# A change to a kernel

A Trainium2 kernel in raw Bass. Each change is traced through the code before it is run; then its result is given, and at the end why.

## The inputs

From the reference program:

~~~python
D_MODEL = 1024
BATCH = 1
SEQ = 512
DEPTH = 1
DEC_BATCH = 8
DEC_SEQ = 16
PAST_LEN = 1024
CHUNK = 64
GM_CHUNK = 128
GM_HEADS = 8
GM_HEAD_DIM = 128
GM_WIDTH = GM_HEADS * GM_HEAD_DIM
SSD_HEADS = 16
SSD_HEAD_DIM = 64
SSD_WIDTH = SSD_HEADS * SSD_HEAD_DIM
SSD_GROUPS = 2
SSD_STATE = 128
CONV_W = 4
CONV_DIM = SSD_WIDTH + 2 * SSD_GROUPS * SSD_STATE
D_MIX = GM_WIDTH + SSD_WIDTH
D_IN_PROJ = 2 * GM_WIDTH + SSD_WIDTH + CONV_DIM + SSD_HEADS
D_FF = 2816
N_MOD = 9
EPS = 1e-6
kernel_name = "hymba_gmlp_ssd_macaron_adaln_stream"
_drawn_inputs = setup_inputs
def setup_inputs(seed: int = 0) -> dict:
    key = jax.random.key(seed)
    ks = jax.random.split(key, 25)
    f32 = jnp.float32
    def nrm(k, shape, s):
        return jax.random.normal(k, shape, f32) * s
    dt0 = jnp.exp(jax.random.uniform(ks[17], (DEPTH, SSD_HEADS), f32, math.log(1e-3), math.log(1e-1)))
    return {
        "x_prompt": nrm(ks[0], (BATCH, SEQ, D_MODEL), 1.0),
        "x_sample": nrm(ks[1], (DEC_BATCH, DEC_SEQ, D_MODEL), 1.0),
        "state_ssm": nrm(ks[2], (DEPTH, DEC_BATCH, SSD_HEADS, SSD_HEAD_DIM, SSD_STATE), 0.1),
        "state_conv": nrm(ks[3], (DEPTH, DEC_BATCH, CONV_W - 1, CONV_DIM), 0.5),
        "c_prompt": nrm(ks[4], (BATCH, D_MODEL), 1.0),
        "c_sample": nrm(ks[5], (DEC_BATCH, D_MODEL), 1.0),
        "w_ada": nrm(ks[6], (DEPTH, D_MODEL, N_MOD * D_MODEL), 0.5 * D_MODEL ** -0.5),
        "b_ada": nrm(ks[7], (DEPTH, N_MOD * D_MODEL), 0.02),
        "norm_g": 1.0 + nrm(ks[8], (DEPTH, 3, D_MODEL), 0.02),
        "ffn_w1": nrm(ks[9], (DEPTH, 2, D_MODEL, 2 * D_FF), D_MODEL ** -0.5),
        "ffn_w2": nrm(ks[10], (DEPTH, 2, D_FF, D_MODEL), D_FF ** -0.5),
        "w_in": nrm(ks[11], (DEPTH, D_MODEL, D_IN_PROJ), D_MODEL ** -0.5),
        "gm_norm_g": 1.0 + nrm(ks[12], (DEPTH, GM_WIDTH), 0.02),
        "gm_ws": nrm(ks[13], (DEPTH, GM_HEADS, GM_CHUNK, GM_CHUNK), GM_CHUNK ** -0.5),
        "gm_b": 1.0 + nrm(ks[14], (DEPTH, GM_HEADS, GM_CHUNK), 0.02),
        "conv_w": nrm(ks[15], (DEPTH, CONV_W, CONV_DIM), CONV_W ** -0.5),
        "conv_b": nrm(ks[16], (DEPTH, CONV_DIM), 0.02),
        "dt_bias": dt0 + jnp.log(-jnp.expm1(-dt0)),
        "a_log": jnp.log(jax.random.uniform(ks[18], (DEPTH, SSD_HEADS), f32, 1.0, 16.0)),
        "d_skip": 1.0 + nrm(ks[19], (DEPTH, SSD_HEADS), 0.1),
        "ssd_norm_g": 1.0 + nrm(ks[20], (DEPTH, SSD_WIDTH), 0.02),
        "w_out": nrm(ks[21], (DEPTH, D_MIX, D_MODEL), D_MIX ** -0.5),
        "final_norm_g": 1.0 + nrm(ks[22], (D_MODEL,), 0.02),
        "w_ada_final": nrm(ks[23], (D_MODEL, 2 * D_MODEL), 0.5 * D_MODEL ** -0.5),
        "b_ada_final": nrm(ks[24], (2 * D_MODEL,), 0.02),
    }
def setup_inputs(seed=0):
    import zlib
    import numpy as np
    out = dict(_drawn_inputs(seed))
    spreads = {}
    factors = {'gm_norm_g': 8.398,
     'gm_b': 46.035,
     'd_skip': 5.295,
     'ssd_norm_g': 32.939,
     'final_norm_g': 2.875,
     'b_ada_final': 2.833}
    for name, (base, spread) in spreads.items():
        noise = np.random.default_rng([zlib.crc32(name.encode()), seed]).standard_normal(out[name].shape)
        drawn = base * np.exp(spread * noise) if base else spread * noise
        out[name] = __import__('jax').numpy.asarray(drawn.astype(out[name].dtype))
    for name, factor in factors.items():
        out[name] = (out[name] * factor).astype(out[name].dtype)
    return out
~~~

## The kernel

This version passes the check below. Parts that the changes do not touch are left out, as marked.

~~~python
from contextlib import ExitStack
import concourse.bass as bass
from concourse import mybir
F32 = mybir.dt.float32
F32R = mybir.dt.float32r
ACT = mybir.ActivationFunctionType
ALU = mybir.AluOpType
AX = mybir.AxisListType
P = 128
D_MODEL = 1024
SEQ = 512
DEC_BATCH = 8
DEC_SEQ = 16
TOK = SEQ + DEC_BATCH * DEC_SEQ
HALF = TOK // 2
BANK = 512
TT = TOK // P
ST = TT - 1
KD = D_MODEL // P
NSTR = 1 + DEC_BATCH
GRP = TOK // DEC_SEQ
D_FF = 2816
FF_TILES = D_FF // P
PARTS = (KD, KD, FF_TILES - 2 * KD)
# ... lines 25 to 31 left out
CONV_DIM = D_MODEL + 2 * SSD_G * NSTATE
CT = CONV_DIM // P
# ... lines 34 to 39 left out
MODT = (N_MOD + 2) * KD
# ... lines 41 to 51 left out
ADA_COLS = 2 * P
ADA_FIRST = 2 * D_MODEL // ADA_COLS
ADA_RING = 4
# ... lines 55 to 63 stand in the diff
                  y_prompt, y_sample, ssm_prompt, conv_prompt, ssm_sample, conv_sample, gm_v_sample):
    top = ExitStack()
    def sb(name, shape, dt=F32, stack=None):
        return (stack or top).enter_context(nc.sbuf_tensor(name, shape, dt))
    def ps(name, cols):
        return top.enter_context(nc.psum_tensor(name, [P, cols], F32))
    def sem(name):
        return top.enter_context(nc.semaphore(name))
    xT = sb("xT", [P, KD * TOK])
    hn_hi = sb("hn_hi", [P, KD * TOK], F32R)
    hn_lo = sb("hn_lo", [P, KD * TOK], F32R)
# ... lines 75 to 77 left out
    modc = sb("modc", [P, MODT, NSTR])
    gate = sb("gate", [P, 3, KD * GRP])
    par = sb("par", [P, N_PAR])
    ident = sb("ident", [P, P])
# ... lines 82 to 84 left out
    after = sb("after", [P, 2, P])
# ... lines 86 to 95 left out
    b_col = sb("b_col", [P, MODT])
    c_f32 = sb("c_f32", [P, KD, QUAD])
    quadsum = sb("quadsum", [P, NSTR])
    vecs = sb("vecs", [P, 3, HEADS])
    reg = ExitStack()
# ... lines 101 to 106 left out
    x_row = [sb(f"x_row{i}", [P, D_MODEL], stack=reg) for i in range(TT)]
    reg.close()
    reg = ExitStack()
    hid_hi = sb("hid_hi", [P, KD * TOK], F32R, reg)
# ... lines 111 to 117 stand in the diff
    ytm = sb("ytm", [P, TT * D_MODEL], stack=reg)
    sub = ExitStack()
# ... lines 120 to 127 left out
    conv_mem = ExitStack()
    tails = sb("tails", [P, CT, TAIL], stack=conv_mem)
# ... lines 130 to 136 stand in the diff
    h0s = [sb(f"h0s{i}", [P, DEC_BATCH, NSTATE], stack=sub) for i in range(H0_RING)]
    h0T = sb("h0T", [P, DEC_BATCH, P], stack=sub)
# ... lines 139 to 157 left out
    reg = ExitStack()
# ... lines 159 to 162 left out
    pB = ps("pB", 2 * BANK)
# ... lines 164 to 169 left out
    c_silu = sem("c_silu")
    c_tr, c_used, quads_done = sem("c_tr"), sem("c_used"), sem("quads_done")
# ... lines 172 to 178 stand in the diff
    w_in_sb = [sem(f"w_in_sb{i}") for i in range(2)]
    whi_done, wlo_done = sem("whi_done"), sem("wlo_done")
    unit_done = sem("unit_done")
# ... lines 182 to 190 left out
    nhi_ready, hn_ready = sem("nhi_ready"), sem("hn_ready")
    st_in, st_tr, st_done = sem("st_in"), sem("st_tr"), sem("st_done")
    dt_tr, dt_z_ready, dt_e_ready = sem("dt_tr"), sem("dt_z_ready"), sem("dt_e_ready")
    pad0_ready = sem("pad0_ready")
# ... lines 195 to 226 left out
    def kxn(w, k, n):
        return w[:, 0:k * n].rearrange("p (k n) -> p k n", n=n)
# ... lines 229 to 235 left out
    def by_group(ap3):
        return ap3.rearrange("p h (g t) -> p h g t", t=DEC_SEQ)
# ... lines 238 to 243 stand in the diff
    hout = [rT[:, 0:BANK], ssum[:, 0:BANK]]
    bblk = btm[:, 0:ST, :].rearrange("p c n -> p (c n)")
# ... lines 246 to 250 left out
    wout = w_out[0].rearrange("(k p) n -> p k n", p=P)
    wada = w_ada[0].rearrange("(k p) n -> p k n", p=P)
    wadaf = w_ada_final.rearrange("(k p) n -> p k n", p=P)
# ... lines 254 to 258 left out
    U_F0 = 0
    U_DT = ffn_units
# ... lines 261 to 263 left out
    U_OG = U_V + 2 * KD
    U_OY = U_OG + KD
    U_F1 = U_OY + KD
    U_END = U_F1 + ffn_units
    acc_h0, acc_h1 = acc[U_V % 2], acc[(U_V + 1) % 2]
    def unit_tiles(n, i=0):
        n += 2 * i if isinstance(i, int) else 0
        for base in (U_F0, U_F1):
            for kh in PARTS:
                base += 2 * kh
                if base <= n < base + KD:
                    return kh
                base += KD
# ... lines 277 to 286 stand in the diff
        def done(self, ins):
            ins.then_inc(self.s, 1)
            self.n += 1
            v = self.n if self.i is None else self.i * self.per + (self.n - self.start * self.per)
            self.eng.wait_ge(self.s, v)
    def repeat(eng, steps, per, start, stop, body):
        if stop - start == 1:
            body(start)
            return
        with eng.Fori(start, stop) as i:
            n0 = steps.n if steps else 0
            if steps:
                steps.i, steps.start, steps.per = i, start, per
            body(i)
            if steps:
                assert steps.n - n0 == per, (steps.n - n0, per)
                steps.n = n0 + per * (stop - start)
# ... lines 304 to 314 stand in the diff
        eng.wait_ge(acc_free[p], (n + 1 - p) // 2)
    LAST_SQUARE = {1: 0, 3: 1, 4: 2}
    ADDED0 = (0, KD, 2 * KD - 1, 3 * KD - 1, 4 * KD - 2)
    def wait(eng, s, v):
        if not isinstance(v, int) or v > 0:
            eng.wait_ge(s, v)
    block = top.enter_context(nc.Block())
    @block.sync
    def _(sp):
        def first_col(col):
            return col if isinstance(col, int) else sp.snap(col)
        def load_unit(n, i, rows, col):
            col = first_col(col)
# ... lines 328 to 364 stand in the diff
                    load_unit(n + d, i, src, i * (2 * P) + (col + d * P))
            return two
        def load_first(m):
            sp.dma_start(kxn(ada_raw[m % ADA_RING], KD, ADA_COLS),
                         wada[:, :, m * ADA_COLS:(m + 1) * ADA_COLS]).then_inc(ada_in[m % ADA_RING], 16)
        sp.dma_start(c_row[0:1, :], c_prompt).then_inc(setup_in, 16)
        sp.dma_start(c_row[1:NSTR, :], c_sample).then_inc(setup_in, 16)
        sp.dma_start(b_row[0:N_MOD * KD, :], b_ada[0].rearrange("(r c) -> r c", c=P)).then_inc(setup_in, 16)
        sp.dma_start(b_row[N_MOD * KD:MODT, :], b_ada_final.rearrange("(r c) -> r c", c=P)).then_inc(setup_in, 16)
        for r, src in ((R_NORM, norm_g[0].rearrange("a (r c) -> (a r) c", c=P)),
# ... lines 375 to 378 left out
            sp.dma_start(p_row[r:r + src.shape[0], :], src).then_inc(setup_in, 16)
        for q, src in enumerate((dt_bias, a_log, d_skip)):
            sp.dma_start(vecs[:, q, :], src[0].partition_broadcast(P)).then_inc(vecs_in, 16)
        for c in range(TT):
            src = x_prompt[0, c * P:(c + 1) * P, :] if c < ST else x_sample.rearrange("b t d -> (b t) d")
            sp.dma_start(x_row[c][:, :], src).then_inc(x_in[c], 16)
        for m in range(ADA_RING):
            load_first(m)
        for m in range(ADA_RING, ADA_FIRST):
            sp.wait_ge(ch_mm, m + 1 - ADA_RING)
# ... lines 389 to 391 left out
        sp.wait_ge(ch_tr, ADA_FIRST)
        sp.wait_ge(xt_tr, TT)
        sp.dma_start(st_row[:, :], state_conv[0].rearrange("b k c -> (b k) c")).then_inc(st_in, 16)
# ... lines 395 to 404 left out
        for d, col in ((0, COL_V), (1, COL_U)):
# ... lines 406 to 417 left out
        def vu(i):
            load_unit(U_V + 2, i, win, i * P + (COL_V + P))
# ... lines 420 to 426 stand in the diff
            cols = slice(f * P, (f + 1) * P)
            sp.dma_start(y_prompt[0].rearrange("(c p) d -> p c d", p=P)[:, :, cols],
                         y_row[:, 0:ST, cols]).then_inc(y_out, 16)
            sp.dma_start(y_sample.rearrange("b t d -> (b t) d")[:, cols], y_row[:, ST, cols]).then_inc(y_out, 16)
        sp.wait_ge(y_out, 2 * 16 * KD)
    @block.gpsimd
    def _(pool):
        st = Steps(pool, pool_step)
        def select(t, pattern, mult, base):
            st.done(nc.gpsimd.affine_select(out=t, in_=t, pattern=pattern, compare_op=ALU.is_ge, fill=0.0,
                                            base=base, channel_multiplier=mult))
        st.done(nc.gpsimd.memset(ident[:, :], 0.0))
        st.done(nc.gpsimd.affine_select(out=ident[:, :], in_=ident[:, :], pattern=[[-1, P]],
                                        compare_op=ALU.not_equal, fill=1.0, base=0, channel_multiplier=1))
# ... lines 441 to 455 left out
        def norm_samples(m, used0, shift, scale):
            pool.wait_ge(rms_mm, m + 1)
            if m != 4:
                nc.gpsimd.memset(ssum[:, :], 0.0).then_inc(ssum_zero, 1)
            pool.wait_ge(mod_ready, (1, 2, 2, 2, 3)[m])
            for f in range(KD):
                t = tms[f % 2]
                if f >= 2:
                    used0(f - 2)
                tv = by_stream(t[:, :])
                per_stream = [modc[:, q + f, 1:NSTR].unsqueeze(2).broadcast_to([P, DEC_BATCH, DEC_SEQ])
                              for q in (scale, shift)]
                st.done(nc.gpsimd.tensor_tensor(out=tv, in0=by_stream(xT[:, f * TOK + SEQ:(f + 1) * TOK]),
                                                in1=per_stream[0], op=ALU.mult))
                if f == 0:
                    pool.wait_ge(rs_ready, m + 1)
# ... lines 472 to 481 stand in the diff
        for q in range(2):
# ... lines 483 to 494 left out
        norm_samples(3, lambda f: pool.wait_ge(hn_ready, 2 * KD + f + 1), 6 * KD, 7 * KD)
        norm_samples(4, lambda f: pool.wait_ge(of_ready, f + 1), 9 * KD, 10 * KD)
    @block.tensor
    def _(pe):
        mm = nc.tensor.matmul
        def unit(n, i, hi, lo, k_ready, ks=None):
            p, kt = n % 2, unit_tiles(n, i)
            wh, wl = kxn(whi[p], kt, P), kxn(wlo[p], kt, P)
            ks = range(kt) if ks is None else ks
            if ks[0] == 0:
                pe.wait_ge(wlo_done, i * 2 + (n + 1))
                wait(pe, acc_free[p], i + n // 2)
            for k in ks:
                k_ready(k)
                for t, (w, a) in enumerate(((wh, hi), (wh, lo), (wl, hi))):
                    for h in range(2):
                        last = mm(acc[p][:, h * BANK:h * BANK + HALF], w[:, k, :],
                                  a[:, k * TOK + h * HALF:k * TOK + (h + 1) * HALF],
                                  start=(k == 0 and t == 0), stop=(k == kt - 1 and t == 2))
            if ks[-1] == kt - 1:
                last.then_inc(unit_done, 1)
        def unit_by_halves(n, i, hi, lo, k_ready):
# ... lines 517 to 519 left out
            wait(pe, acc_free[p], i + n // 2)
# ... lines 521 to 534 left out
        def hn_wait(m):
            return lambda k: pe.wait_ge(hn_ready, m * KD + k + 1)
        def mean_square(m):
            out = acc[0] if m == 0 else pC
            j = LAST_SQUARE.get(m)
            pe.wait_ge(sq_added, ADDED0[m] + KD - (j is not None))
# ... lines 541 to 558 left out
        def to_tokens(out, src, used, v):
            wait(pe, used, v)
# ... lines 561 to 572 left out
        for c in range(TT):
            pe.wait_ge(x_in[c], 16)
            wait(pe, xt_done, c - 1)
            for f in range(KD):
                last = nc.tensor.transpose(acc[c % 2][:, f * P:(f + 1) * P], x_row[c][:, f * P:(f + 1) * P],
                                           ident[:, :])
# ... lines 579 to 595 stand in the diff
                last = mm(ch_cols[bank][:, f * NSTR:(f + 1) * NSTR], row[:, f * P:(f + 1) * P], quadsum[:, :],
                          start=True, stop=True)
            last.then_inc(ch_tr, 1)
# ... lines 599 to 601 left out
        for m in range(ADA_FIRST + 1):
            if m == ADA_FIRST:
                mean_square(0)
            if m < ADA_FIRST:
                wait(pe, ch_row, m - 1)
                first_rows(m)
            if m:
# ... lines 609 to 664 stand in the diff
        def x_pair(i):
            if after_first(i):
                unit(U_X, i, hn_hi, hn_lo, lambda k: None)
# ... lines 668 to 684 left out
        pe.wait_ge(conv_done, CT)
# ... lines 686 to 691 left out
        pe.wait_ge(xcv_ready, CT)
# ... lines 693 to 803 left out
        def mix(h):
            pe.wait_ge(vn_ready, h + 1)
            wait(pe, mix_used, h)
# ... lines 807 to 810 left out
        def vu(i):
# ... lines 812 to 814 left out
            to_tokens(pB, tmp[0], vc_ready, i).then_inc(vt_tr, 1)
# ... lines 816 to 823 left out
        to_tokens(pB, tmp[0], vc_ready, 0).then_inc(vt_tr, 1)
        vu(1)
        repeat(pe, None, 0, 2, KD, vu)
        for d in range(2):
            unit(U_OG + d, 0, gm_hi, gm_lo, lambda k: pe.wait_ge(gm_ready, KD - 1), ks=range(KD - 1))
# ... lines 829 to 840 left out
        def oy(i):
            for d in range(2):
                unit(U_OY + d, i, hn_hi, hn_lo, lambda k: pe.wait_ge(yfm_split, k + 1))
        repeat(pe, None, 0, 0, KD // 2 - 1, oy)
        unit(U_OY + KD - 2, 0, hn_hi, hn_lo, lambda k: None)
# ... lines 846 to 851 stand in the diff
        for f in range(KD):
# ... lines 853 to 857 left out
    def _(act):
        st = Steps(act, act_step)
        A = nc.scalar.activation
        def hi(n, i=0):
# ... lines 862 to 865 left out
            wait(act, unit_done, i * 2 + (n - 1))
            A(whi[p][:, 0:w], wraw[p][:, 0:w], ACT.Copy).then_inc(whi_done, 1)
        def done(n, i=0):
            act.wait_ge(unit_done, i * 2 + (n + 1))
# ... lines 870 to 872 left out
        def copy_r(m):
            act.wait_ge(r_tr, 2 * m + 1)
            A(rT[:, SEQ:TOK], pC[:, SEQ:TOK], ACT.Copy).then_inc(rs_ready, 1)
            act.wait_ge(r_tr, 2 * m + 2)
            A(rT[:, 0:SEQ], pC[:, 0:SEQ], ACT.Copy).then_inc(rinv_ready, 1)
# ... lines 878 to 884 left out
        def norm(m, hn0, shift, dst=None):
            for f in range(KD):
                b = modc[:, shift + f, 0:1]
                if dst is None:
# ... lines 889 to 891 left out
                    A(hn_hi[:, f * TOK + SEQ:(f + 1) * TOK], tms[f % 2][:, :], ACT.Copy).then_inc(nhi_ready, 1)
                else:
                    act.wait_ge(prod_ready, prod0[0] + f + 1)
                    wait(act, of_tr, f - 1)
                    A(dst[f % 2][:, 0:SEQ], tmp[f % 2][:, 0:SEQ], ACT.Identity, bias=b)
                    act.wait_ge(tms_ready, tms0[0] + f + 1)
                    A(dst[f % 2][:, SEQ:TOK], tms[f % 2][:, :], ACT.Copy).then_inc(of_ready, 1)
# ... lines 899 to 907 left out
        A(c_f32[:, :, 0:NSTR], c_cols, ACT.Copy).then_inc(c_used, 1)
        def copy_x(c):
            act.wait_ge(xt_tr, c + 1)
            A(xT[:, :].rearrange("p (f t) -> p f t", t=TOK)[:, :, c * P:(c + 1) * P],
              acc[c % 2][:, :].rearrange("p (f t) -> p f t", t=P), ACT.Copy).then_inc(xt_done, 1)
        def chunk_row(i, m, bank, row):
            act.wait_ge(ch_mm, i + (m + 1))
            A(row[:, :], ch_rows[bank], ACT.Copy).then_inc(ch_row, 1)
# ... lines 916 to 918 left out
        def first_square(f):
            wait(act, sq_added, f - 1)
            A(tmp[f % 2][:, :], tile(xT, f), ACT.Square).then_inc(sq_ready, 1)
        def first_row(m):
            wait(act, ch_tr, m - 1)
# ... lines 924 to 930 left out
        hi(U_F0)
        rms_root(0)
# ... lines 933 to 971 stand in the diff
                        elif last:
                            act.wait_ge(x_ready, i * 2 + (x0[0] + d + 1))
                            act.wait_ge(sq_added, i * 2 + (squares + d))
                            A(sq[:, :], tile(xT, i * 2 + d), ACT.Square).then_inc(sq_ready, 1)
                if part == 2:
# ... lines 977 to 982 stand in the diff
        norm(0, 0, 0)
        ffn(U_F0, 0, KD)
        rms_root(1)
        hi(U_DT + 1)
# ... lines 987 to 997 stand in the diff
            st.done(A(dt_e[:, :], dt_e[:, :], ACT.Exp, scale=-1.0))
            A(dt_e[:, :], dt_e[:, :], ACT.Ln, bias=1.0).then_inc(dt_e_ready, 1)
        def xbc(n, i, j):
# ... lines 1001 to 1003 left out
            wait(act, conv_done, i * 2 + (j - 1))
            A(xpad[b][:, 3:3 + HALF], acc[p][:, 0:HALF], ACT.Copy)
            A(xpad[b][:, 3 + HALF:PAD_P], acc[p][:, BANK:BANK + SEQ - HALF], ACT.Copy)
            A(by_stream(xpad[b][:, PAD_P:PAD], PAD_S)[:, :, 3:PAD_S],
              by_stream(acc[p][:, BANK + SEQ - HALF:BANK + HALF]), ACT.Copy).then_inc(acc_free[p], 1)
# ... lines 1009 to 1012 left out
            if j < XT_:
                dst = tmp[b]
                wait(act, conv_tr, i * 2 + (j - 1))
# ... lines 1016 to 1020 left out
        def conv_out(i, j):
# ... lines 1022 to 1026 left out
            A(dst, pB[:, 0:TOK].rearrange("p (c n) -> p c n", c=TT), ACT.Copy).then_inc(conv_tr_used, 1)
# ... lines 1028 to 1079 left out
        def vu(i):
# ... lines 1081 to 1091 left out
            wait(act, vt_tr, i)
# ... lines 1093 to 1111 left out
        for f in range(KD):
            act.wait_ge(yp_ready, f + 1)
            A(tile(hn_hi, f), tmp[f % 2][:, :], ACT.Copy).then_inc(yhi_ready, 1)
# ... lines 1115 to 1118 left out
        for f in range(KD):
            if f:
                hi(U_OY + f + 1)
            wait(act, sq_added, ADDED0[3] + f)
# ... lines 1123 to 1127 left out
        x0[0] += KD
        rms_root(3)
# ... lines 1130 to 1135 stand in the diff
        act.wait_ge(mod_ready, 3)
        norm(4, 0, 9 * KD, y_fm)
    @block.vector
    def _(dve):
        V = nc.vector
        st = Steps(dve, dve_step)
# ... lines 1142 to 1148 left out
        def done(n, i=0):
            dve.wait_ge(unit_done, i * 2 + (n + 1))
# ... lines 1151 to 1181 left out
        def add_square(k, square=sq):
            dve.wait_ge(sq_ready, k + 1)
            V.tensor_tensor(out=ssum[:, :], in0=ssum[:, :], in1=square[:, :], op=ALU.add).then_inc(sq_added, 1)
# ... lines 1185 to 1187 left out
        def norm(m, shift, scale, to_hn=True):
# ... lines 1189 to 1194 left out
            for f in range(KD):
                if f == 1 and to_hn:
                    dve.wait_ge(ssum_zero, (1, 2, 0, 3)[m])
                if f + 1 < KD:
                    if f >= 1:
                        dve.wait_ge(*((hn_ready, nhi0[0] + f) if to_hn else (of_ready, f)))
# ... lines 1201 to 1209 left out
                V.tensor_tensor(out=hn_lo[:, b:c], in0=tms[f % 2][:, :], in1=hn_hi[:, b:c].bitcast(F32),
                                op=ALU.subtract).then_inc(hn_ready, 1)
# ... lines 1212 to 1214 left out
        V.tensor_copy(b_col[:, :], pB[:, BANK:BANK + MODT])
        st.done(V.tensor_copy(par[:, :], pB[:, BANK + P:BANK + P + N_PAR]))
# ... lines 1217 to 1222 stand in the diff
            V.tensor_tensor(out=modc[:, bass.ds(i * 2 + 2 * m, 2), :],
                            in0=ch_cols[bank].rearrange("p (f c) -> p f c", c=NSTR), in1=b, op=ALU.add
                            ).then_inc(ch_sum, 1)
        for m in range(1, ADA_FIRST, 2):
# ... lines 1227 to 1242 left out
        def spread_gate(q, factor):
            v = modc[:, (3 * q + 2) * KD:(3 * q + 3) * KD, :]
            g = gate[:, q, :].rearrange("p (f g) -> p f g", f=KD)
            V.tensor_scalar(out=g[:, :, 0:GRP - DEC_BATCH],
                            in0=v[:, :, 0:1].broadcast_to([P, KD, GRP - DEC_BATCH]),
                            scalar1=factor, scalar2=None, op0=ALU.mult)
            st.done(V.tensor_scalar(out=g[:, :, GRP - DEC_BATCH:GRP], in0=v[:, :, 1:NSTR],
                                    scalar1=factor, scalar2=None, op0=ALU.mult))
        dve.wait_ge(ch_sum, ADA_FIRST)
        norm_scale(R_NORM, KD).then_inc(mod_ready, 1)
        def ffn(u0, q, t0, sq0):
            first_one = u0 == U_F0
# ... lines 1255 to 1261 stand in the diff
                    done(n + 1, i)
                    evacuated(dve, n, i)
                    wait(dve, hid_ready, i + h0)
                    V.tensor_tensor(out=split2(hidp[:, :]), in0=split2(silg[:, :]), in1=halves(acc[(n + 1) % 2]),
                                    op=ALU.mult).then_inc(acc_free[(n + 1) % 2], 1)
# ... lines 1267 to 1297 stand in the diff
                            continue
                        lo(n + d + 1, i)
# ... lines 1300 to 1308 stand in the diff
        ffn(U_F0, 0, 0, KD)
# ... lines 1310 to 1315 stand in the diff
            V.tensor_copy(by_stream(xpad[b][:, PAD_P:PAD], PAD_S)[:, :, 0:3],
                          stT[:, bass.ds(i * 2 + j, 1), :].rearrange("p a (b k) -> p (a b) k", k=3))
            evacuated(dve, n, i)
            t = tails[:, bass.ds(i * 2 + j, 1), :].rearrange("p a r -> p (a r)")
# ... lines 1320 to 1322 left out
            wait(dve, xcv_ready, i * 2 + j)
# ... lines 1324 to 1343 left out
        for j in range(XT_, CT):
            if j == DT_AT:
                dve.wait_ge(dt_tr, 1)
                V.tensor_tensor(out=by_tile(dt_z),
                                in0=pC[:, 0:TT * 32].rearrange("p (c h) -> p c h", h=32)[:, :, 16:32],
                                in1=per_head[0], op=ALU.add).then_inc(dt_z_ready, 1)
# ... lines 1350 to 1362 left out
        def make_wd(s):
            c, g, h0, x = parts(s)
# ... lines 1365 to 1368 left out
        def make_xdt(s):
            c, g, h0, x = parts(s)
# ... lines 1371 to 1373 left out
        def make_g(s):
            c, g, h0, x = parts(s)
# ... lines 1376 to 1383 left out
        def add_before(s):
            c, g, h0, x = parts(s)
# ... lines 1386 to 1389 left out
        def add_within(s):
            c, g, h0, x = parts(s)
# ... lines 1392 to 1399 left out
        for a, b, src in ((0, n_p, pB[:, :]), (n_p, TT * SSD_G, pC[:, BANK:BANK + SSD_G * P])):
# ... lines 1401 to 1404 left out
        for s in range(ST * SSD_G):
            c, g, h0, x = parts(s)
# ... lines 1407 to 1488 left out
        for kind, src in enumerate((pB, pC)):
# ... lines 1490 to 1607 left out
~~~

## The check

Each version is built for the chip and then run in the instruction-level simulator with its race detector on. The run must end, and the outputs must be finite and agree with the reference within bounds. A version can fail by a data race, a semaphore race, a deadlock, NaN or inf, wrong values, a read of memory that it has not written, or a refusal by the build. The simulator fills memory that was never written with NaN and refuses most reads of bytes that still belong to an earlier tile.

## Change 1, to the kernel above

~~~diff
--- before.py
+++ after.py
@@ -55,9 +55,8 @@
 QUAD = 32
 ADA_MAIN = N_MOD * D_MODEL // ADA_COLS
 ADA_ALL = (N_MOD + 2) * D_MODEL // ADA_COLS
-CH_PAIR = (ADA_FIRST, ADA_FIRST + PARTS[0] + KD // 2, ADA_FIRST + PARTS[0] + PARTS[1] + KD)
-CH_DOWN = (CH_PAIR[0] + PARTS[0], CH_PAIR[1] + PARTS[1])
-CH_LAST = ADA_MAIN - CH_PAIR[2]
+QUADS = (ADA_ALL - ADA_FIRST) // 4
+Q_GAP = (6, 7)
 def trunk_program(nc, x_prompt, x_sample, state_ssm, state_conv, c_prompt, c_sample, w_ada, b_ada, norm_g,
                   ffn_w1, ffn_w2, w_in, gm_norm_g, gm_ws, gm_b, conv_w, conv_b, dt_bias, a_log, d_skip,
                   ssd_norm_g, w_out, final_norm_g, w_ada_final, b_ada_final,
@@ -111,7 +110,7 @@
     hid_lo = sb("hid_lo", [P, KD * TOK], F32R, reg)
     silg = sb("silg", [P, TOK], stack=reg)
     hidp = sb("hidp", [P, TOK], stack=reg)
-    sraw = sb("sraw", [P, KD * ADA_COLS], stack=reg)
+    sraw = [sb(f"sraw{j}", [P, KD * ADA_COLS], stack=reg) for j in range(4)]
     srow = sb("srow", [P, ADA_COLS], stack=reg)
     reg.close()
     reg = ExitStack()
@@ -130,7 +129,7 @@
     tail_row = sb("tail_row", [TAIL, CONV_DIM], stack=conv_mem)
     xpad = [sb(f"xpad{i}", [P, PAD], stack=conv_mem) for i in range(2)]
     cacc = sb("cacc", [P, PAD], stack=conv_mem)
-    sb("st_above_ffn", [P, 4480], stack=conv_mem)
+    sb("st_above_ffn", [P, 6880], stack=conv_mem)
     stT = sb("stT", [P, CT, TAIL - 3], stack=conv_mem)
     st_row = sb("st_row", [TAIL - 3, CONV_DIM], stack=conv_mem)
     conv_mem.close()
@@ -172,7 +171,8 @@
     par_tr = sem("par_tr")
     xt_tr, xt_done = sem("xt_tr"), sem("xt_done")
     ada_in = [sem(f"ada_in{i}") for i in range(ADA_RING)]
-    s_in = sem("s_in")
+    s_in = [sem(f"s_in{j}") for j in range(4)]
+    q_mm, q_row, q_tr, q_sum = sem("q_mm"), sem("q_row"), sem("q_tr"), sem("q_sum")
     ch_mm, ch_row, ch_tr, ch_sum = (
         sem("ch_mm"), sem("ch_row"), sem("ch_tr"), sem("ch_sum"))
     mod_ready = sem("mod_ready")
@@ -238,6 +238,7 @@
     def by_stream(ap, n=DEC_SEQ):
         return ap.rearrange("p (b t) -> p b t", t=n)
     ch_rows = [pC[:, i * BANK:i * BANK + ADA_COLS] for i in range(2)]
+    q_rows, q_cols = pB[:, 0:ADA_COLS], pB[:, BANK:BANK + 2 * P]
     ch_cols = [pB[:, i * BANK:i * BANK + 2 * NSTR] for i in range(2)]
     xdt, xds = sq[:, 0:HG * HDIM], xadd[:, 0:HG * HDIM]
     yt1, yt2 = tmp[0][:, 0:HG * HDIM], tmp[1][:, 0:HG * HDIM]
@@ -277,10 +278,10 @@
         return KD
     def part_unit(u0, part):
         return u0 + sum(2 * kh + KD for kh in PARTS[:part])
-    def chunks_of(u0, part):
-        if u0 == U_F0:
-            return (CH_LAST if part == 2 else PARTS[part]), CH_PAIR[part]
-        return (PARTS[0], ADA_MAIN) if part == 0 else (0, None)
+    QUAD_ROWS = {(U_F0, 0): {3: 0, 7: 1}, (U_F0, 1): {3: 3, 7: 4}, (U_F1, 0): {4: 8}}
+    QUAD_COLS = {(U_F0, 0): {4: 0}, (U_F0, 1): {0: 2, 4: 3}, (U_F0, 2): {0: 5}, (U_F1, 0): {1: 7, 5: 8}}
+    DOWN_ROWS = {(U_F0, 0): 2, (U_F0, 1): 5}
+    DOWN_COLS = {(U_F0, 0): 1, (U_F0, 1): 4}
     class Steps:
         def __init__(self, eng, s):
             self.eng, self.s, self.n, self.i, self.start, self.per = eng, s, 0, None, 0, 0
@@ -304,11 +305,18 @@
                 steps.i = None
     def after_first(i):
         return not isinstance(i, int) or i > 0
-    def repeat_peeled(eng, stop, body, n):
-        peel = n in (U_F0, U_F1)
-        if peel:
-            body(0)
-        repeat(eng, None, 0, int(peel), stop, body)
+    def pairs_of(eng, u0, part, body, rows_done, last_alone):
+        kh, rows = PARTS[part], QUAD_ROWS.get((u0, part), {})
+        alone = set(QUAD_COLS.get((u0, part), {})) | ({0} if part == 0 else set()) | ({kh - 1} if last_alone else set())
+        i = 0
+        while i < kh:
+            stop = i + 1
+            while i not in alone and stop < kh and stop not in alone and stop - 1 not in rows:
+                stop += 1
+            repeat(eng, None, 0, i, stop, body)
+            i = stop
+            if i - 1 in rows:
+                rows_done(rows[i - 1])
     def evacuated(eng, n, i=0):
         eng.wait_ge(acc_free[n % 2], i + (n // 2 + 1))
     def all_evacuated(eng, p, n):
@@ -328,37 +336,37 @@
             wait(sp, wlo_done, n - 1 + i * 2)
             k = unit_tiles(n, i)
             sp.dma_start(kxn(wraw[n % 2], k, P), rows[:, :, bass.ds(col, P)]).then_inc(w_in_sb[n % 2], 16)
-        def load_chunk(i, m, src, m0):
-            col = first_col(i * ADA_COLS + (m - m0) * ADA_COLS)
-            wait(sp, ch_mm, i + m)
-            sp.dma_start(kxn(sraw, KD, ADA_COLS), src[:, :, bass.ds(col, ADA_COLS)]).then_inc(s_in, 16)
+        def load_chunk(m):
+            src, c = (wada, m) if m < ADA_MAIN else (wadaf, m - ADA_MAIN)
+            j, quad = m % 4, (m - ADA_FIRST) // 4
+            wait(sp, q_mm, quad)
+            sp.dma_start(kxn(sraw[j], KD, ADA_COLS), src[:, :, c * ADA_COLS:(c + 1) * ADA_COLS]).then_inc(s_in[j], 16)
         def load_ffn(u0, a):
+            m = ADA_FIRST if u0 == U_F0 else ADA_FIRST + 4 * QUADS - 4
             for part, kh in enumerate(PARTS):
                 n, h0 = part_unit(u0, part), PART0[part]
-                def pair(i, n=n, h0=h0, part=part, chunk=None, src=wada, m0=0):
+                def pair(i, n=n, h0=h0, part=part):
                     if not isinstance(i, int) or n + i > U_F0:
                         load_unit(n, i, w1[a], i * P + h0 * P)
                         load_unit(n + 1, i, w1[a], i * P + (D_FF + h0 * P))
-                    if chunk is not None:
-                        load_chunk(i, chunk, src, m0)
-                have = 0
-                if u0 == U_F0:
-                    have = CH_LAST if part == 2 else kh
-                    if part == 0:
-                        pair(0, chunk=CH_PAIR[0])
-                    repeat(sp, None, 0, int(part == 0), have, lambda i: pair(i, chunk=CH_PAIR[part]))
-                elif part == 0:
-                    have = kh
-                    repeat(sp, None, 0, 0, kh, lambda i: pair(i, chunk=ADA_MAIN, src=wadaf, m0=ADA_MAIN))
+                have = (8, 8, 4)[part] if u0 == U_F0 else (4, 0, 0)[part]
+                for i in range(have):
+                    pair(i)
+                    load_chunk(m)
+                    m += 1
                 if have < kh:
                     repeat(sp, None, 0, have, kh, pair)
                 n += 2 * kh
                 def down(i, n=n, h0=h0, kh=kh, part=part):
                     for d in range(2):
                         load_unit(n + d, i, w2[a, :, h0:h0 + kh, :], i * (2 * P) + d * P)
-                    if u0 == U_F0 and part < 2:
-                        load_chunk(i, CH_DOWN[part], wada, 0)
-                repeat(sp, None, 0, 0, KD // 2, down)
+                if u0 == U_F0 and part < 2:
+                    for i in range(KD // 2):
+                        down(i)
+                        load_chunk(m)
+                        m += 1
+                else:
+                    repeat(sp, None, 0, 0, KD // 2, down)
         def load_two(n, src, col):
             def two(i):
                 for d in range(2):
@@ -420,7 +428,11 @@
             load_unit(U_V + 3, i, win, i * P + (COL_U + P))
         repeat(sp, None, 0, 0, KD - 1, vu)
         repeat(sp, None, 0, 0, KD // 2, load_two(U_OG, wout[:, 0:KD, :], 0))
-        repeat(sp, None, 0, 0, KD // 2, load_two(U_OY, wout[:, KD:2 * KD, :], 0))
+        for i in range(KD // 2):
+            load_two(U_OY, wout[:, KD:2 * KD, :], 0)(i)
+            if i == 0:
+                sp.wait_ge(unit_done, U_OY)
+            load_chunk(ADA_FIRST + 4 * Q_GAP[1] + i)
         load_ffn(U_F1, 1)
         for f in range(KD):
             sp.wait_ge(of_done, f + 1)
@@ -472,10 +484,10 @@
                 st.done(nc.gpsimd.tensor_tensor(out=t[:, :], in0=t[:, :], in1=rT[:, SEQ:TOK], op=ALU.mult))
                 nc.gpsimd.tensor_tensor(out=tv, in0=tv, in1=per_stream[1], op=ALU.add).then_inc(tms_ready, 1)
         norm_samples(0, lambda f: pool.wait_ge(hn_ready, f + 1), 0, KD)
-        pool.wait_ge(unit_done, U_DT)
+        norm_samples(1, lambda f: pool.wait_ge(hn_ready, KD + f + 1), 3 * KD, 4 * KD)
+        pool.wait_ge(q_mm, Q_GAP[0] + 1)
         for i in range(2):
             nc.gpsimd.memset(xpad[i][:, 0:CONV_W - 1], 0.0).then_inc(pad0_ready, 1)
-        norm_samples(1, lambda f: pool.wait_ge(hn_ready, KD + f + 1), 3 * KD, 4 * KD)
         pool.wait_ge(tail_done, 1)
         pool.dma_start(conv_prompt[0, 0], tail_row[0:CONV_W - 1, :]).then_inc(tail_out, 16)
         pool.dma_start(conv_sample[0].rearrange("b k c -> (b k) c"), tail_row[CONV_W - 1:TAIL, :]).then_inc(tail_out, 16)
@@ -579,17 +591,30 @@
             last.then_inc(xt_tr, 1)
         pe.wait_ge(c_used, 1)
         pe.wait_ge(quads_done, 1)
+        def quad_rows(quad):
+            for j in range(4):
+                pe.wait_ge(s_in[j], 16 * (quad + 1))
+            if quad == 0:
+                pe.wait_ge(ch_sum, ADA_FIRST)
+            else:
+                pe.wait_ge(q_row, quad)
+            for k in range(KD):
+                for j in range(4):
+                    last = mm(q_rows[j * QUAD:(j + 1) * QUAD, :], c_f32[:, k, :], kxn(sraw[j], KD, ADA_COLS)[:, k, :],
+                              start=(k == 0), stop=(k == KD - 1))
+            last.then_inc(q_mm, 1)
+        def quad_cols(quad):
+            pe.wait_ge(q_row, quad + 1)
+            wait(pe, q_sum, quad)
+            for t in range(2):
+                last = nc.tensor.transpose(q_cols[:, t * P:(t + 1) * P], srow[:, t * P:(t + 1) * P], ident[:, :])
+            last.then_inc(q_tr, 1)
         def cond_rows(bank, raw):
             for k in range(KD):
                 q = k % (P // QUAD)
                 last = mm(ch_rows[bank][q * QUAD:(q + 1) * QUAD, :], c_f32[:, k, :], kxn(raw, KD, ADA_COLS)[:, k, :],
                           start=(k < P // QUAD), stop=(k >= KD - P // QUAD))
             last.then_inc(ch_mm, 1)
-        def chunk_rows(i, m, bank):
-            pe.wait_ge(s_in, i * 16 + 16 * (m - ADA_FIRST + 1))
-            if isinstance(i, int) and m == ADA_FIRST:
-                pe.wait_ge(ch_row, m)
-            cond_rows(bank, sraw)
         def chunk_cols(i, m, bank, row):
             pe.wait_ge(ch_row, i + (m + 1))
             for f in range(2):
@@ -609,56 +634,51 @@
                 wait(pe, ch_sum, m - 2)
                 chunk_cols(0, m - 1, (m - 1) % 2, ada_row[(m - 1) % 2])
         def ffn(u0, m, t0):
-            first_one = u0 == U_F0
             for part, kh in enumerate(PARTS):
                 n = part_unit(u0, part)
-                def pair(i, n=n, chunk=None):
-                    first_pair = not after_first(i) and n == u0
-                    if first_pair:
+                def pair(i, n=n, cols=QUAD_COLS.get((u0, part), {})):
+                    if not after_first(i) and n == u0:
                         two_units(n, hn_wait(m))
-                    else:
-                        unit(n, i, hn_hi, hn_lo, lambda k: None)
-                    if chunk is not None:
-                        chunk_rows(i, chunk, 0)
-                    if not first_pair:
-                        unit(n + 1, i, hn_hi, hn_lo, lambda k: None)
-                    if chunk is not None:
-                        pe.wait_ge(ch_sum, i + chunk)
-                        chunk_cols(i, chunk, 0, srow)
-                have, chunk = chunks_of(u0, part)
-                if have:
-                    repeat_peeled(pe, have, lambda i: pair(i, chunk=chunk), n)
-                if have < kh:
-                    repeat(pe, None, 0, have, kh, pair)
+                        return
+                    unit(n, i, hn_hi, hn_lo, lambda k: None)
+                    if isinstance(i, int) and i in cols:
+                        quad_cols(cols[i])
+                    unit(n + 1, i, hn_hi, hn_lo, lambda k: None)
+                pairs_of(pe, u0, part, pair, quad_rows, False)
                 def hid_wait(k, have=t0 + PART0[part], kh=kh):
                     if k in (0, kh - 1):
                         pe.wait_ge(hid_ready, have + (kh if k else kh - 1))
-                def down(i, n=n + 2 * kh, part=part, final=False):
-                    chunk = CH_DOWN[part] if first_one and part < 2 else None
+                def down(i, n=n + 2 * kh, final=False, quad=None):
                     unit(n, i, hid_hi, hid_lo, hid_wait)
-                    if chunk is not None:
-                        chunk_rows(i, chunk, 0)
+                    if quad is not None:
+                        quad_cols(quad)
                     if final:
                         unit_by_halves(n + 1, i, hid_hi, hid_lo, hid_wait)
                     else:
                         unit(n + 1, i, hid_hi, hid_lo, hid_wait)
-                    if chunk is not None:
-                        pe.wait_ge(ch_sum, i + chunk)
-                        chunk_cols(i, chunk, 0, srow)
-                repeat(pe, None, 0, 0, KD // 2 - (part == 2), down)
+                quad = DOWN_COLS.get((u0, part))
+                if quad is not None:
+                    down(0, quad=quad)
+                repeat(pe, None, 0, int(quad is not None), KD // 2 - (part == 2), down)
                 if part == 2:
                     down(KD // 2 - 1, final=True)
+                if (u0, part) in DOWN_ROWS:
+                    quad_rows(DOWN_ROWS[u0, part])
         spread_r(0)
         ffn(U_F0, 0, 0)
         mean_square(1)
         spread_r(1)
         pe.wait_ge(st_in, 16)
+        pe.wait_ge(q_sum, Q_GAP[0])
         for j in range(CT):
-            last = mm(pB[:, j * 24:(j + 1) * 24], st_row[0:24, j * P:(j + 1) * P], ident[0:24, 0:24],
+            last = mm(pB[:, BANK + j * 24:BANK + (j + 1) * 24], st_row[0:24, j * P:(j + 1) * P], ident[0:24, 0:24],
                       start=True, stop=True)
         last.then_inc(st_tr, 1)
+        quad_rows(Q_GAP[0])
         two_units(U_DT, hn_wait(1))
         pe.wait_ge(st_done, 1)
+        quad_cols(Q_GAP[0])
+        pe.wait_ge(q_sum, Q_GAP[0] + 1)
         def conv_tr_tile(p, i, j, src=None):
             pe.wait_ge(xcv_ready, i * 2 + (j + 1))
             to_tokens(pB, tmp[p] if src is None else src, conv_tr_used, i * 2 + j).then_inc(conv_tr, 1)
@@ -846,6 +866,7 @@
         unit_by_halves(U_OY + KD - 1, 0, hn_hi, hn_lo, lambda k: None)
         mean_square(3)
         spread_r(3)
+        quad_rows(Q_GAP[1])
         ffn(U_F1, 2, FF_TILES)
         mean_square(4)
         spread_r(4)
@@ -933,39 +954,29 @@
         hi(U_F0 + 1)
         first_row(ADA_FIRST - 1)
         copy_r(0)
-        def stream_row(i, m):
-            if not (isinstance(i, int) and m == ADA_FIRST):
-                act.wait_ge(ch_tr, i + m)
-            chunk_row(i, m, 0, srow)
+        def quad_row(quad):
+            act.wait_ge(q_mm, quad + 1)
+            wait(act, q_tr, quad)
+            A(srow[:, :], q_rows, ACT.Copy).then_inc(q_row, 1)
         def ffn(u0, t0, squares):
             first_one = u0 == U_F0
             for part, kh in enumerate(PARTS):
                 n = part_unit(u0, part)
                 h0 = t0 + PART0[part]
-                def pair(i, n=n, h0=h0, chunk=None):
+                def pair(i, n=n, h0=h0):
                     if after_first(i) or n != u0:
                         hi(n + 1, i)
                     done(n, i)
                     wait(act, hid_ready, i + h0)
                     A(split2(silg[:, :]), halves(acc[n % 2]), ACT.Silu).then_inc(acc_free[n % 2], 1)
                     hi(n + 2, i)
-                    if chunk is not None:
-                        stream_row(i, chunk)
                     evacuated(act, n + 1, i)
                     A(tile(hid_hi, i), hidp[:, :], ACT.Copy).then_inc(hhi_ready, 1)
-                have, chunk = chunks_of(u0, part)
-                if have:
-                    repeat_peeled(act, min(have, kh - 1), lambda i: pair(i, chunk=chunk), n)
-                if have < kh - 1:
-                    repeat(act, None, 0, have, kh - 1, pair)
-                pair(kh - 1, chunk=chunk if have == kh else None)
+                pairs_of(act, u0, part, pair, quad_row, True)
                 n += 2 * kh
                 def down(i, n=n, last=(part == 2), part=part):
-                    chunk = CH_DOWN[part] if first_one and part < 2 else None
                     for d in range(2):
                         hi(n + d + 1, i)
-                        if d == 0 and chunk is not None:
-                            stream_row(i, chunk)
                         if last and d and isinstance(i, int):
                             act.wait_ge(sq_added, i * 2 + (squares + d))
                             last_square(1 if first_one else 4, i * 2 + (x0[0] + d + 1))
@@ -977,6 +988,8 @@
                     sqrt_table()
                 repeat(act, None, 0, 0, KD // 2 - 1, down)
                 down(KD // 2 - 1)
+                if (u0, part) in DOWN_ROWS:
+                    quad_row(DOWN_ROWS[u0, part])
             x0[0] += KD
         x0 = [0]
         act.wait_ge(mod_ready, 1)
@@ -987,11 +1000,12 @@
         copy_r(1)
         act.wait_ge(mod_ready, 2)
         norm(1, 0, 3 * KD)
+        quad_row(Q_GAP[0])
         done(U_DT)
         A(sq[96:P, :].rearrange("p (h x) -> p h x", h=2), halves(acc[U_DT % 2])[96:P], ACT.Copy
           ).then_inc(acc_free[U_DT % 2], 1)
         act.wait_ge(st_tr, 1)
-        A(stT[:, :, :], pB[:, 0:CT * 24].rearrange("p (j r) -> p j r", r=24), ACT.Copy).then_inc(st_done, 1)
+        A(stT[:, :, :], pB[:, BANK:BANK + CT * 24].rearrange("p (j r) -> p j r", r=24), ACT.Copy).then_inc(st_done, 1)
         def softplus():
             act.wait_ge(dt_z_ready, 1)
             st.done(A(dt_e[:, :], dt_z[:, :], ACT.Abs))
@@ -1130,6 +1144,7 @@
         hi(U_F1 + 1)
         copy_r(3)
         norm(3, 0, 6 * KD)
+        quad_row(Q_GAP[1])
         ffn(U_F1, FF_TILES, ADDED0[4])
         rms_root(4)
         copy_r(4)
@@ -1217,6 +1232,13 @@
         V.tensor_reduce(out=quadsum[:, :], in_=ident[:, :].rearrange("p (q c) -> p c q", c=QUAD)[:, 0:NSTR, :],
                         axis=AX.X, op=ALU.add).then_inc(quads_done, 1)
         st.done(V.memset(ssum[:, :], 0.0))
+        def quad_sum(quad):
+            dve.wait_ge(q_tr, quad + 1)
+            base = 2 * ADA_FIRST + 8 * quad
+            V.tensor_tensor(out=modc[:, base:base + 8, :].rearrange("p (j t) c -> p j t c", t=2),
+                            in0=q_cols.rearrange("p (t j c) -> p j t c", t=2, c=QUAD)[:, :, :, 0:NSTR],
+                            in1=b_col[:, base:base + 8].rearrange("p (j t) -> p j t", t=2).unsqueeze(3
+                                ).broadcast_to([P, 4, 2, NSTR]), op=ALU.add).then_inc(q_sum, 1)
         def chunk_sum(i, m, bank):
             dve.wait_ge(ch_tr, i + (m + 1))
             b = b_col[:, bass.ds(i * 2 + 2 * m, 2)].unsqueeze(2).broadcast_to([P, 2, NSTR])
@@ -1255,7 +1277,7 @@
             for part, kh in enumerate(PARTS):
                 n = part_unit(u0, part)
                 h0 = t0 + PART0[part]
-                def pair(i, n=n, h0=h0, chunk=None):
+                def pair(i, n=n, h0=h0, cols=QUAD_COLS.get((u0, part), {})):
                     if after_first(i) or n != u0:
                         lo(n + 1, i)
                     lo(n + 2, i)
@@ -1267,31 +1289,25 @@
                     dve.wait_ge(hhi_ready, i + (h0 + 1))
                     V.tensor_tensor(out=tile(hid_lo, i), in0=hidp[:, :], in1=tile(hid_hi, i).bitcast(F32),
                                     op=ALU.subtract).then_inc(hid_ready, 1)
-                    if chunk is not None:
-                        chunk_sum(i, chunk, 0)
-                have, chunk = chunks_of(u0, part)
-                if have:
-                    repeat_peeled(dve, min(have, kh - 1), lambda i: pair(i, chunk=chunk), n)
-                if have < kh - 1:
-                    repeat(dve, None, 0, have, kh - 1, pair)
-                pair(kh - 1, chunk=chunk if have == kh else None)
+                    if isinstance(i, int) and i in cols:
+                        quad_sum(cols[i])
+                pairs_of(dve, u0, part, pair, lambda quad: None, True)
                 n += 2 * kh
                 if first_one and part == 0:
-                    dve.wait_ge(ch_sum, 3 * KD // 2)
+                    dve.wait_ge(q_sum, 1)
                     spread_gate(0, 0.5)
                 if first_one and part == 2:
-                    dve.wait_ge(ch_sum, ADA_MAIN)
+                    dve.wait_ge(q_sum, Q_GAP[0])
                     spread_gate(1, 1.0)
-                    spread_gate(2, 0.5)
                     for row, scale in ((R_NORM + KD, 4 * KD), (R_NORM + 2 * KD, 7 * KD)):
                         ins = norm_scale(row, scale)
                     ins.then_inc(mod_ready, 1)
                 if not first_one and part == 0:
-                    dve.wait_ge(ch_sum, ADA_ALL)
+                    dve.wait_ge(q_sum, QUADS)
                     norm_scale(R_FINAL, 10 * KD).then_inc(mod_ready, 1)
                 last = part == 2
-                def down(i, n=n, last=last, part=part):
-                    chunk = CH_DOWN[part] if first_one and part < 2 else None
+                quad = DOWN_COLS.get((u0, part))
+                def down(i, n=n, last=last, quad=quad):
                     for d in range(2):
                         if last and d and isinstance(i, int):
                             add_gated_by_halves(1 if first_one else 4, n + d + 2 * i, q)
@@ -1300,9 +1316,11 @@
                         add_gated(n + d, i, i * 2 + d, q, last)
                         if last:
                             add_square(i * 2 + (sq0 + d))
-                    if chunk is not None:
-                        chunk_sum(i, chunk, 0)
-                repeat(dve, st, 0 if last else 2, 0, KD // 2 - 1, down)
+                    if quad is not None and isinstance(i, int) and i == 0:
+                        quad_sum(quad)
+                if quad is not None:
+                    down(0)
+                repeat(dve, st, 0 if last else 2, int(quad is not None), KD // 2 - 1, down)
                 down(KD // 2 - 1)
         dve.wait_ge(mod_ready, 1)
         norm(0, 0, KD)
@@ -1310,6 +1328,9 @@
         r_of(1)
         lo(U_DT + 1)
         norm(1, 3 * KD, 4 * KD)
+        quad_sum(Q_GAP[0])
+        dve.wait_ge(q_sum, Q_GAP[0] + 1)
+        spread_gate(2, 0.5)
         dve.wait_ge(st_done, 1)
         def xbc(n, i, j):
             b = j % 2
~~~

### Trace

1. The hunks in order.
- Constants: `QUADS`, `Q_GAP` replace `CH_*`.
- SBUF: `sraw` becomes four buffers, and `st_above_ffn` grows.
- Semaphores and PSUM: `s_in[0..3]`, `q_mm`, `q_row`, `q_tr`, `q_sum` are new. `q_rows` is `pB` bank 0, `q_cols` is `pB` bank 1.
- Schedule tables and `pairs_of` replace `chunks_of` and `repeat_peeled`.
- SP: `load_chunk` and unrolled `load_ffn`; quad 7 loads among the `U_OY` loads.
- Pool: the xpad memset moves behind `norm_samples(1)` and waits on `q_mm`.
- PE: `quad_rows`, `quad_cols`; the state transposes move to bank 1.
- ACT: `quad_row`. DVE: `quad_sum`, gates, peeled `down(0)`.

2. Chunk counts. `ADA_COLS` is 256, so `ADA_FIRST`=8, `ADA_MAIN`=36, `ADA_ALL`=44, `QUADS`=9. The first FFN loads 8+4+8+4+4 = 28 chunks, m=8..35, quads 0 to 6. The gap loads `ADA_FIRST + 4 * Q_GAP[1] + i` = 36..39, quad 7. The second FFN starts at 8+36-4 = 40 and loads 40..43, quad 8. At m=36 the source becomes `wadaf` with c=0. Since 8 is divisible by 4, `m % 4` is the position inside the quad. Every chunk appears once.

3. Do the split loops visit every pair on each engine? PE, part 0: alone={0,4}. The spans are 0, 1..3, rows 0, 4, 5..7, rows 1. ACT and DVE add 7: 0, 1..3, 4, 5..6, 7. For part 2, kh=6 and alone={0} on PE, so 0 and 1..5; ACT splits off 5. Second FFN, part 0: 0, 1, 2..4, rows 8, 5, 6..7. Each index in `QUAD_COLS` is a plain integer, so `isinstance(i, int) and i in cols` is met on PE and DVE alike.

4. Can `sraw` be overwritten early? `wait(sp, q_mm, quad)` for quad 1 needs the matmuls of quad 0. Those wait for `s_in[j]` at 16, one DMA per semaphore in flight. Quad 6 needs 112, quad 8 needs 144. No second DMA on one `s_in[j]` can start before `q_mm` advances, so partial counts cannot mix.

5. Deadlock near pair 4: SP loads units 8 and 9, then waits for `q_mm` at 1. DVE in pair 4 wants unit 10. PE's `quad_rows(0)` follows unit 7, whose weights were split in pair 3, so it does not need DVE's pair 4. ACT's `quad_row(0)` follows its pair 3 and needs only that PE work. At the part boundary SP loads units 24, 25 and waits for `q_mm` 3. PE reaches `quad_rows(2)` after unit 23, already split. In part 2, `quad_rows(5)` precedes the first pair and releases quad 6. No cycle appears.

6. Bank 0. First use: `pe.wait_ge(ch_sum, ADA_FIRST)` covers DVE's reads of `ch_cols`. Later, `q_row >= quad` covers ACT's read. Four matmul groups are open at once, at partitions 0, 32, 64, 96. The Trainium skill's PSUM page bounds clearing by bank and quadrant, so they do not clear each other. Each has start at k=0 and stop at k=7.

7. Bank 1. `quad_cols` waits `q_row >= quad+1` and `q_sum >= quad`. The orders of quads on PE, ACT and DVE agree: 0 at pair 4, 1 at `down(0)`, 2 and 3 in part 1, 4 at its `down(0)`, 5 at part 2 pair 0. `srow` is rewritten only after `wait(act, q_tr, quad)`. For quad 8 that means `q_tr` 8, given by pair 1 of the second FFN.

8. Layout: the transpose of half t puts chunk j, stream c at column t*128+j*32+c. `quad_sum` writes row base+2j+t with base=16+8*quad. Its output, input and bias cover 4x2x9 elements, as the broadcast `[P, 4, 2, NSTR]` says. The operand has three free dimensions and only one PSUM input. Quad 8 ends at row 88, which is `MODT`.

9. Are modulation rows ready at use? Gate 0 reads rows 16..23: `q_sum` 1. Gate 1 reads 40..47 and the scales 32..39 and 56..63: `q_sum` 6 covers through 63. Gate 2 reads 64..71, quad 6, after `q_sum` 7. Final shift 72..79 and scale 80..87 come after `q_sum` 9. `mod_ready` still counts 1, 2, 3.

10. Gap after the first FFN. PE waits `q_sum` 6, writes state transposes to bank 1 (288 columns, fits), then rows of quad 6 to bank 0, then `two_units`. It waits `st_done` before `quad_cols(6)`. ACT runs `norm(1)`, `quad_row(6)`, `done(U_DT)`, then the `stT` copy. DVE runs `norm(1)`, `quad_sum(6)`, then waits `st_done`. PE's `q_mm` 7 precedes its wait on hn, and `two_units` needs norm results, split weights and freed accumulators, none of which waits for PE's later work. No cycle. Conversion transposes to `pB` follow `q_sum` 7.

11. Pool memset of xpad may overlay the larger `sraw`. `pool.wait_ge(q_mm, Q_GAP[0] + 1)` puts it behind the last read of quad 6 and behind all earlier PE units. `norm_samples(1)` touches `tms`, `rT`, `xT`, not xpad. The moved wait is stronger than before.

12. Does `st_row`, loaded before the FFN, stay above `sraw` and `srow`? The FFN set is 20480+20480+2560+2560+32768+1024 = 79872 bytes, 24576 more than before, while the pad grows by 9600. The printed part under `stT` is ytm 20480, tails about 1296, tail_row 6144, xpad and cacc about 8000, pad 27520: about 63400. Roughly 16400 bytes must come from lines 120 to 127, which are left out. Bfm, Cfm and token-side B tiles of 5120 bytes each would be about that size, but this cannot be settled. The total SBUF sum cannot be formed either.

13. Peeled `down(0)` on DVE: two steps are counted as integers, then `repeat` starts at 1 with per 2. `i * per + (n - start * per)` gives the running value plus 2(i-1). Correct.

14. Quad 7 lands in memory that the mixer used. `sp.wait_ge(unit_done, U_OY)` holds it until the units that read `gm_hi` and `gm_lo` are done. `ytm` lies at offset 0 to 20480, under `sraw` at 46080. Other mixer buffers there are in left-out lines. SP has already loaded U_OY and U_OY+1, so the wait cannot starve the last OG unit. PE's `quad_rows(7)` precedes the second FFN, so `q_mm` 8 arrives for chunk 40. ACT takes it after `norm(3)`, before pair 0, and the read in pair 1 finds `q_row` 8.

15. The early overlay: `sraw` lies over `x_row`. SP passes `ch_tr` at `ADA_FIRST` and `xt_tr` at `TT` before these loads, which closes that overlap.

16. Weighing: counters, banks, layouts and both gaps agree in the printed code. The riskiest new access is the fourfold `sraw`: its reload is closed by `wait(sp, q_mm, quad)`, its overlay on xpad by the `q_mm` wait on Pool. The residual risk is the overlay with `st_row` or mixer buffers. The forecast is a pass.

Verdict before the run: it passes the check (chance of passing: 73 in 100).

### Result

The version passed the check. It also gave the right result on a Trainium2 chip.

## Why change 1 passed

A near version failed with a data race:

~~~text
RaceCondition: Single-core race (core 0)
READ(sraw0) without proper synchronization with prior op WRITE(xpad1) which is Pool instruction #49, but this READ is only synchronized with Pool instructions through #47.
Prior Instruction I-766 :  PL Memset out=[dt.float32@xpad1_set:[[667, 128], [1, 3]]] mode=Const constant=0  update:S[pad0_ready]++1
Current Instruction I-3136 :  PE Matmult out=[dt.float32@pB_set:[[1024, 32], [1, 256]]] in=[dt.float32@sraw0_set+512:[[2048, 128], [1, 256]], dt.float32@c_f32_set+64:[[256, 128], [1, 32]]] start_tensor_calc=False stop_tensor_calc=False tile_size=(128, 32) tile_position=(0, 0) 
~~~

From that version to this one:

~~~diff
--- before.py
+++ after.py
@@ -485,8 +485,8 @@
                 nc.gpsimd.tensor_tensor(out=tv, in0=tv, in1=per_stream[1], op=ALU.add).then_inc(tms_ready, 1)
         norm_samples(0, lambda f: pool.wait_ge(hn_ready, f + 1), 0, KD)
-        pool.wait_ge(unit_done, U_DT)
+        norm_samples(1, lambda f: pool.wait_ge(hn_ready, KD + f + 1), 3 * KD, 4 * KD)
+        pool.wait_ge(q_mm, Q_GAP[0] + 1)
         for i in range(2):
             nc.gpsimd.memset(xpad[i][:, 0:CONV_W - 1], 0.0).then_inc(pad0_ready, 1)
-        norm_samples(1, lambda f: pool.wait_ge(hn_ready, KD + f + 1), 3 * KD, 4 * KD)
         pool.wait_ge(tail_done, 1)
         pool.dma_start(conv_prompt[0, 0], tail_row[0:CONV_W - 1, :]).then_inc(tail_out, 16)
@@ -1006,5 +1006,5 @@
           ).then_inc(acc_free[U_DT % 2], 1)
         act.wait_ge(st_tr, 1)
-        A(stT[:, :, :], pB[:, 0:CT * 24].rearrange("p (j r) -> p j r", r=24), ACT.Copy).then_inc(st_done, 1)
+        A(stT[:, :, :], pB[:, BANK:BANK + CT * 24].rearrange("p (j r) -> p j r", r=24), ACT.Copy).then_inc(st_done, 1)
         def softplus():
             act.wait_ge(dt_z_ready, 1)
~~~

The FFN buffers and the convolution buffers are overlays of one region. In the printed allocation order `sraw0` starts where the single `sraw` started and has its size, and the convolution buffers up to `xpad1` did not move, so `xpad1` lay over those bytes before the change too. What is new is that the last read of the ring before the mixer comes after the last FFN unit. Pool writes `xpad[i][:, 0:CONV_W - 1]` early, while PE reads quad 6 from `sraw` only after the FFN, in `quad_rows(Q_GAP[0])`.

The near version waited `pool.wait_ge(unit_done, U_DT)`. That count is full once the last FFN unit ends, before the quad 6 rows, so the memset could land on loaded weights. Its message names this pair: the Pool Memset of `xpad1`, I-766, against PE Matmult I-3136 on `sraw0_set+512`. With `c_f32_set+64`, that is k=2 of slot 0. The other line that differs, the bank that ACT's `stT` copy reads, mends a separate fault that this message does not report: the near version copied from bank 0 while PE wrote the state transposes to bank 1.

In this version `norm_samples(1)` comes first, and `pool.wait_ge(q_mm, Q_GAP[0] + 1)` waits for 7. That increment rides on the last quad 6 matmul, and the Trainium skill's TensorE page says matmuls complete in program order, so all four slots, 8192 bytes each, are already read. No cycle results: `quad_rows(6)` needs the loads, `q_row` 6 and `q_sum` 6, none of them given by Pool's memset. The rule comes from code and message: a write into an overlay must wait for the last reader of the older buffer.

The trace in hindsight. The forecast was right. Step 11 decided it: it suspected that xpad overlays the larger `sraw` and closed this with the `q_mm` wait.

The recount gives 28 chunks in the first FFN, 79872 bytes for the FFN set, 63444 below `stT` from printed shapes, and row 88 as the end.

Step 12 left `st_row` open on left-out lines and guessed at their buffers. Step 14 left the mixer buffers open. The clean simulator run settles both for the checker, and the SBUF total too. The correct chip result is one separate run.

To carry over. When the last read of a buffer inside an overlaid region moves past a phase boundary, whether or not the buffer also grows, check every early write into the overlaying buffers, memsets of pads included, against a semaphore that the new last reader increments.
